# A change to a kernel

A Trainium2 kernel in raw Bass. Each change is traced through the code before it is run; then its result is given, and at the end why.

## The inputs

From the reference program:

~~~python
D_MODEL = 1024
BATCH = 1
SEQ = 256
DEPTH = 2
DEC_BATCH = 1
DEC_SEQ = 64
PAST_LEN = 256
CHUNK = 64
D_PLE = 256
N_ATT = (DEPTH + 1) // 2
N_REC = DEPTH // 2
HEAD_DIM = 64
FOX_HEADS = 8
Q_BLOCK = 128
SWA_HEADS = 8
SWA_KV_HEADS = 2
SWA_GROUP = SWA_HEADS // SWA_KV_HEADS
WINDOW = 128
WINDOW_CHUNKS = WINDOW // CHUNK
ML_HEADS = 4
ML_QK = 128
ML_V = 256
D_FF = 4096
CONV_W = 3
EPS = 1e-6
NEG = -1e30
ATT_SIZES = (FOX_HEADS * HEAD_DIM, FOX_HEADS * HEAD_DIM, FOX_HEADS * HEAD_DIM, FOX_HEADS, SWA_HEADS * HEAD_DIM, SWA_KV_HEADS * HEAD_DIM, SWA_KV_HEADS * HEAD_DIM)
REC_SIZES = (ML_HEADS * ML_QK, ML_HEADS * ML_QK, ML_HEADS * ML_V, ML_HEADS, ML_HEADS, ML_HEADS * ML_V)
ATT_IN = 3 * FOX_HEADS * HEAD_DIM + FOX_HEADS + SWA_HEADS * HEAD_DIM + 2 * SWA_KV_HEADS * HEAD_DIM
REC_IN = 2 * ML_HEADS * ML_QK + 2 * ML_HEADS * ML_V + 2 * ML_HEADS
ATT_OUT = (FOX_HEADS + SWA_HEADS) * HEAD_DIM
REC_OUT = ML_HEADS * ML_V
~~~

The reference program's inputs, by name, type and shape:

~~~text
x_prompt: float32 [1, 256, 1024]
x_sample: float32 [1, 64, 1024]
p_prompt: float32 [2, 1, 256, 256]
p_sample: float32 [2, 1, 64, 256]
cache_fox_k: float32 [1, 1, 256, 8, 64]
cache_fox_v: float32 [1, 1, 256, 8, 64]
cache_fox_logf: float32 [1, 1, 256, 8]
cache_swa_k: float32 [1, 1, 128, 2, 64]
cache_swa_v: float32 [1, 1, 128, 2, 64]
state_mlstm_c: float32 [1, 1, 4, 128, 256]
state_mlstm_n: float32 [1, 1, 4, 128]
state_mlstm_m: float32 [1, 1, 4]
state_ffn_conv: float32 [2, 1, 2, 4096]
ln_mix_pre: float32 [2, 1024]
ln_mix_post: float32 [2, 1024]
ln_ffn_pre: float32 [2, 1024]
ln_ffn_post: float32 [2, 1024]
w_att_in: float32 [1, 1024, 2312]
fox_fb: float32 [1, 8]
swa_sink: float32 [1, 8]
w_att_out: float32 [1, 1024, 1024]
w_rec_in: float32 [1, 1024, 3080]
rec_ig_b: float32 [1, 4]
rec_fg_b: float32 [1, 4]
rec_norm: float32 [1, 1024]
w_rec_out: float32 [1, 1024, 1024]
w_ffn_up: float32 [2, 1024, 8192]
ffn_conv_w: float32 [2, 3, 4096]
ffn_conv_b: float32 [2, 4096]
w_ffn_down: float32 [2, 4096, 1024]
w_ple: float32 [2, 256, 1024]
w_ple_gate: float32 [2, 1024, 1024]
~~~

## The kernel

This version passes the check below. Parts that the changes do not touch are left out, as marked.

~~~python
from contextlib import ExitStack
import concourse.bass as bass
from concourse import mybir
ACT = mybir.ActivationFunctionType
ALU = mybir.AluOpType
F32 = mybir.dt.float32
F32R = mybir.dt.float32r
X = mybir.AxisListType.X
P = 128
D = 1024
KT = D // P
TP, TS = 256, 64
T = TP + TS
FF = 4096
FT = FF // P
# ... lines 16 to 18 left out
MH, DK, DV = 4, 128, 256
EPS = 1e-6
NEG = -1e30
R = 4
# ... lines 23 to 29 left out
UNITS, at = {}, 0
for l, n_in in ((0, len(ATT_COLS)), (1, len(REC_COLS))):
    for name, n in ((f"in{l}", n_in), (f"out{l}", 8), (f"ple_a{l}", 1), (f"up{l}", 2 * FT), (f"down{l}", FT), (f"ple_b{l}", 1), (f"gate{l}", 8)):
        UNITS[name] = at
        at += n
N_UNITS = at
AHEAD = 3
# ... lines 37 to 66 left out
def group_order():
# ... lines 68 to 81 left out
    for l in range(2):
        if l:
            for e in recurrent_events():
                if e[0] == "unit":
# ... lines 86 to 97 left out
        ple = [(f"ple{l}", i) for i in range(8)]
        o += [("Cp", h) for h in range(MH)] + ple[0:4] if l else ple[0:4]
        o += [(f"up{l}", i) for i in range(2 * FT)]
        o += [(f"down{l}", i) for i in range(8)] + ple[4:8]
        o += [(f"gate{l}", i) for i in range(8)]
    return o
GROUPS = {key: n for n, key in enumerate(group_order())}
assert len(GROUPS) == len(group_order())
def group_banks():
    fixed = {("pt_e", 7): 4, ("pt_o", 7): 5, ("pt_s", 7): 6}
# ... lines 108 to 113 stand in the diff
        b = fixed.get(key)
        if b is None:
            k = int(key[0] in upper)
            b = 4 * k + turn[k] % 4
            turn[k] += 1
        banks.append(b)
        previous.append(last.get(b))
        last[b] = n
    return banks, previous
BANKS, PREVIOUS = group_banks()
NORMS = {f"{stage}{l}": 4 * l + i for l in range(2) for i, stage in enumerate(("mixpre", "mixpost", "ffnpre", "ffnpost"))}
DIRECT = 2
WHOLE = tuple(stage for stage in NORMS if not stage.startswith("ffnpost"))
ADDED = {stage: range(DIRECT + 1 if stage.startswith("ffnpre") else 1, KT if stage in WHOLE else KT - 1) for stage in NORMS}
def added(stage, n):
    return sum(len(ADDED[s]) for s in NORMS if NORMS[s] < NORMS[stage]) + n
def eights(stage, j):
    return 8 * (NORMS[stage] // 2) + j + 1
def encoder_step(nc, I, O):
    ctx = ExitStack()
    with ctx:
# ... lines 135 to 137 left out
        def sem(name):
            if name not in made:
                made[name] = ctx.enter_context(nc.semaphore(name))
            return made[name]
        ARENA = 2 * FT * T * 4
        arena = sb("arena", [P, ARENA // 4])
        nc_at = nc.alloc_sbuf_tensor_at
        base = nc.sbuf_base - ARENA
# ... lines 146 to 200 left out
        Y = scratch("Y", [P, 2, 3, DV])
# ... lines 202 to 204 left out
        G = scratch("G", [P, T])
# ... lines 206 to 211 left out
        hH = sb("hH", [P, KT, T], F32R)
        hL = sb("hL", [P, KT, T], F32R)
        mix = sb("mix", [P, KT, T])
        sqb = sb("sqb", [P, KT, T])
        raw = sb("raw", [P, R, D])
        wh = sb("wh", [P, R, D], F32R)
        wl = sb("wl", [P, R, D], F32R)
        gp = sb("gp", [P, 2, T + 4])
        cv = sb("cv", [P, 2, T + 2])
        us = sb("us", [P, 2, T])
        fb = sb("fb", [P, 2, T])
        obuf = fb
        lfz = [us[0:8, 0, :], us[0:8, 1, :], fb[0:8, 0, :]]
        zi, zf, zl, lf1 = us[0:4, 0, :], us[0:4, 1, :], fb[0:4, 0, :], fb[0:4, 1, :]
        Brow, mu = cv[0:4, 0, 0:T], cv[0:4, 1, 0:T]
        Frow = cv[:].rearrange("p s t -> p (s t)")[0:8, 0:TP + PAST + TS]
        rstd = sb("rstd", [P, T])
        PC = sb("PC", [P, 2, P])
        NC = sb("NC", [P, 2, P])
        cs = sb("cs", [P, 4, FT])
        peH = sb("peH", [P, 4, T], F32R)
        peL = sb("peL", [P, 4, T], F32R)
        wnH = sb("wnH", [P, KT, 8], F32R)
        wnL = sb("wnL", [P, KT, 8], F32R)
        wide0 = sb("wide0", [P, KT, 40], F32R)
        ple_a = sb("ple_a", [P, 2, T])
        ident = sb("ident", [P, P])
        ones = sb("ones", [P, P])
        cst = sb("cst", [P, 6])
        mark = sb("mark", [1, 1])
        ms = sb("ms", [P, 3])
        rcol = sb("rcol", [P, 3])
# ... lines 244 to 249 stand in the diff
        def gid(name, i=0):
            return GROUPS[name, i]
        def gbank(g):
            return bank[BANKS[g]]
        def done(g):
            return bank_done[BANKS[g]]
        READ = {}
        def read_by(name, signal, n, earlier=0):
            for i in range(n):
# ... lines 259 to 265 left out
        for l in range(2):
# ... lines 267 to 272 left out
            for i in range(2 * FT):
                READ[gid(f"up{l}", i)] = (("us" if i % 2 else "gp") + str(l), i // 2 + 1)
# ... lines 275 to 286 left out
        for gi in range(len(GROUPS)):
# ... lines 288 to 290 left out
        def bank_free(eng, g):
            if PREVIOUS[g] is not None:
                name, value = READ[PREVIOUS[g]]
                eng.wait_ge(sem(name), value)
        def bank_full(eng, g, it=0):
            signal, value = FULL[g]
            eng.wait_ge(signal, value + it)
        def x_added(eng, stage, j):
            eng.wait_ge(sem("x_vector"), KT * (NORMS[stage] // 2) + j + 1)
        def add_squares(eng, ops, stage, tiles=range(KT)):
            base = ADDED[stage][0] - 1
            for n, j in enumerate(ADDED[stage]):
                if j not in tiles:
                    continue
                eng.wait_ge(sem("sq"), 8 * NORMS[stage] + j + 1)
                if n:
                    eng.wait_ge(sem("sq_added"), added(stage, n))
                ops.tensor_tensor(sqb[:, base, :], sqb[:, base, :], sqb[:, j, :], ALU.add).then_inc(sem("sq_added"), 1)
# ... lines 309 to 313 left out
        def _(sp):
            def load(u):
                if u >= R:
                    sp.wait_ge(lo_ready, u - R + 1)
                sp.dma_start(raw[:, u % R, :], I["weights"][u]).then_inc(raw_landed[u % R], 16)
            def looped_loads(u0, n):
                with sp.Fori(0, n // R) as it:
                    for s in range(R):
                        u = u0 + s
                        sp.wait_ge(lo_ready, it * R + (u - R + 1))
                        src = I["weights"][bass.ds(it * R + u, 1)].rearrange("a p c -> (a p) c")
                        sp.dma_start(raw[:, u % R, :], src).then_inc(raw_landed[u % R], 16)
# ... lines 326 to 332 left out
            def first_loads():
# ... lines 334 to 337 left out
                sp.dma_start(bcol[:], I["bias"]).then_inc(sem("ld_bias"), 16)
# ... lines 339 to 365 left out
        def _(pool):
# ... lines 367 to 369 left out
            def link(ins):
                n[0] += 1
                ins.then_inc(ch, 1)
# ... lines 373 to 394 left out
            g.memset(gp[:], 0.0).then_inc(sem("const2"), 1)
# ... lines 396 to 403 left out
            for l in range(2):
                if l == 0:
                    def spread_queries(s):
                        pool.wait_ge(sem("in_read0"), 3 + s if s < 4 else 7 + 3 * (s - 4))
                        tile = 4 + s if s < 4 else s - 4
                        g.tensor_copy(QB[0:64, s, 0:64], mix[0:64, tile, TP:T]).then_inc(sem("queries"), 1)
                        g.tensor_copy(QB[64:128, s, 64:128], mix[64:128, tile, TP:T]).then_inc(sem("queries"), 1)
                    pool.wait_ge(sem("PT_zero"), 1)
                    pool.wait_ge(sem("in_read0"), 1)
                    for group in range(2):
                        for half in range(2):
                            g.tensor_copy(kdup[64 * half:64 * half + 64, group, :], kplain[64 * group:64 * group + 64, :]).then_inc(sem("keys_doubled"), 1)
# ... lines 416 to 432 left out
                else:
# ... lines 434 to 456 left out
                    for e in recurrent_events():
                        if e[0] == "W":
# ... lines 459 to 461 left out
                            g.tensor_tensor(mix[:, h, TP:T], mix[:, h, TP:T], sdec[:, h, :], ALU.mult).then_inc(sem("q_scaled"), 1)
                        elif e[0] == "Y":
                            h = e[1]
                            pool.wait_ge(sem("Yvar"), h + 1)
                            g.tensor_tensor(yf["w"][:, h % 2, :], yf["v"][:, h % 2, :], cst[:, 2:5], ALU.pow).then_inc(sem("Yroot"), 1)
# ... lines 467 to 479 left out
                def ffn_round(it):
                    for s in range(2):
                        pool.wait_ge(sem(f"gelu{l}"), it * 2 + (s + 1))
                        pool.wait_ge(sem(f"us{l}"), it * 2 + (s + 1))
# ... lines 484 to 493 left out
                pool.wait_ge(sem(f"f{l}"), FT)
# ... lines 495 to 498 left out
        def _(pe):
            mmul = nc.tensor.matmul
            trans = nc.tensor.transpose
            def block3(u, k, out, rh, rl, first, last, end):
                a, b = wh[:, u % R, k * P:(k + 1) * P], wl[:, u % R, k * P:(k + 1) * P]
                mmul(out, a, rh[:, k, :], start=first, stop=False)
                mmul(out, a, rl[:, k, :], start=False, stop=False)
                m = mmul(out, b, rh[:, k, :], start=False, stop=last)
                if end:
                    m.then_inc(unit_used, 1)
            def unit(u, out, rh, rl, first=True, last=True, hook=None, it=0, ks=range(8)):
                if 0 in ks:
                    pe.wait_ge(lo_ready, it + (u + 1))
                for k in ks:
                    if hook:
                        hook(k)
                    block3(u, k, out, rh, rl, first and k == 0, last and k == 7, k == 7)
            def ahead(us, gs, rh, rl, hi_wait, lo_wait, summed=None):
                for k in range(8):
# ... lines 518 to 524 stand in the diff
                            pe.wait_ge(lo_ready, u + 1)
                        for w in (wh, wl):
                            mmul(gbank(gi)[:, 0:T], w[:, u % R, k * P:(k + 1) * P], rh[:, k, :], start=w is wh and k == 0, stop=False)
                    lo_wait(k)
                    for u, gi in zip(us, gs):
# ... lines 530 to 549 stand in the diff
                    m = trans(bank[5][:, tokens], rcol[:, t:t + 1].to_broadcast([P, P]), ident[:])
                m.then_inc(sem("rms_rows"), 1)
            def rms_at(stage, at):
                return lambda k: spread_rms(stage) if k == at else None
            pe.wait_ge(sem("const"), 1)
            pe.wait_ge(sem("const_step"), 3)
            for i in range(WARM):
                mmul(bank[7][:, 0:P], ones[:], ident[:], start=True, stop=True)
            def first_units():
                out = [gbank(gid("in0", i))[:, 0:T] for i in range(FIRST)]
                def hi_hi(i, k):
                    if k == 0:
                        bank_free(pe, gid("in0", i))
                        pe.wait_ge(hi_ready, i + 1)
                    pe.wait_ge(sem("h_hi"), k + 1)
                    mmul(out[i], wh[:, i, k * P:(k + 1) * P], hH[:, k, :], start=k == 0, stop=False)
                def lo_hi(i, k):
                    if k == 0:
                        pe.wait_ge(lo_ready, i + 1)
                    mmul(out[i], wl[:, i, k * P:(k + 1) * P], hH[:, k, :], start=False, stop=False)
                def hi_lo(i, k):
                    pe.wait_ge(sem("h_lo"), k + 1)
                    m = mmul(out[i], wh[:, i, k * P:(k + 1) * P], hL[:, k, :], start=False, stop=k == 7)
                    if k == 7:
                        m.then_inc(unit_used, 1)
# ... lines 575 to 619 left out
            def out_block(l, i, at):
                gi, u = gid(f"out{l}", i), UNITS[f"out{l}"] + i
                pe.wait_ge(sem(f"o_lo{l}"), at + 1)
                if at == 0:
                    bank_free(pe, gi)
                    pe.wait_ge(lo_ready, u + 1)
# ... lines 626 to 754 left out
            def input_recurrent():
                for e in recurrent_events():
                    name, a = e[0], e[1:]
                    if name == "unit":
                        if a[0] == 0:
                            ahead([UNITS["in1"], UNITS["in1"] + 1], [gid("in1", 0), gid("in1", 1)], hH, hL, *prenorm_waits("mixpre1"))
# ... lines 761 to 775 left out
                    elif name == "spread":
# ... lines 777 to 781 left out
                        mmul(gbank(gi)[:, 0:T], selM[:, h:h + 1].to_broadcast([P, P]), NM[:], start=True, stop=True).then_inc(done(gi), 1)
                    elif name == "W":
# ... lines 784 to 790 left out
                        mmul(b[:, 384:448], k[:, T - P:T], q[:, TP:T], start=True, stop=True).then_inc(done(gi), 1)
# ... lines 792 to 814 left out
                        pe.wait_ge(sem("P"), h + 1)
# ... lines 816 to 827 left out
                    elif name == "Cs":
# ... lines 829 to 832 left out
                        mmul(gbank(gi)[:, 0:DV + 1], Kg[:, h, 2, :], Vaug[:, h, 2, :], start=True, stop=True).then_inc(done(gi), 1)
# ... lines 834 to 842 left out
            for l in range(2):
# ... lines 844 to 854 left out
                def ple_blocks(first, end):
                    for i in range(first, end):
                        gi = gid(f"ple{l}", i)
                        bank_free(pe, gi)
                        u = UNITS[f"ple_{'ab'[i // 4]}{l}"]
                        pe.wait_ge(lo_ready, u + 1)
                        out = gbank(gi)[:, 0:T]
                        for k in range(2):
                            c = k * 512 + (i % 4) * P
                            a, b = wh[:, u % R, c:c + P], wl[:, u % R, c:c + P]
                            mmul(out, a, peH[:, 2 * l + k, :], start=k == 0, stop=False)
                            mmul(out, a, peL[:, 2 * l + k, :], start=False, stop=False)
                            m = mmul(out, b, peH[:, 2 * l + k, :], start=False, stop=k == 1)
                        m.then_inc(unit_used if i % 4 == 3 else done(gi), 1)
                if l == 1:
                    pe.wait_ge(sem("C_new"), MH)
                if l == 1:
                    prompt_state(0)
                    stats(f"mixpost{l}")
                    prompt_state(1)
                    spread_rms(f"mixpost{l}")
                    prompt_state(2)
                    prompt_state(3)
                    ple_blocks(0, 4)
                else:
                    ple_blocks(0, 1)
                    stats(f"mixpost{l}")
                    ple_blocks(1, 2)
# ... lines 883 to 896 stand in the diff
                for i in range(8):
                    gi = gid(f"down{l}", i)
                    bank_free(pe, gi)
                    for q in range(4):
                        unit(u0 + 4 * i + q, gbank(gi)[:, 0:T], FH[:, 8 * q:8 * q + 8, :], FL[:, 8 * q:8 * q + 8, :], q == 0, q == 3,
                             hook=(lambda k: pe.wait_ge(sem(f"f_lo{l}"), 8 * q + k + 1)) if i == 0 else None)
                stats(f"ffnpost{l}")
                ple_blocks(4, 5)
                spread_rms(f"ffnpost{l}")
                ple_blocks(5, 8)
                u0 = UNITS[f"gate{l}"]
                ahead(range(u0, u0 + AHEAD), [gid(f"gate{l}", i) for i in range(AHEAD)], OH, OL,
                      lambda k: pe.wait_ge(sem("xs_hi"), 8 * l + k + 1), lambda k: pe.wait_ge(sem("xs_lo"), 8 * l + k + 1))
                for i in range(AHEAD, 8):
                    gi = gid(f"gate{l}", i)
                    bank_free(pe, gi)
                    unit(u0 + i, gbank(gi)[:, 0:T], OH, OL)
        @block.scalar
        def _(act):
            A = nc.scalar.activation
            act.dma_start(NC[:], I["norms"]).then_inc(sem("ld_norms"), 16)
            def hi(u, it=None):
                if it is None:
                    if u >= N_UNITS:
                        return
                    act.wait_ge(raw_landed[u % R], 16 * (u // R + 1))
                    if u >= R:
                        act.wait_ge(unit_used, u - R + 1)
                else:
# ... lines 926 to 934 stand in the diff
                A(hH[:, j, :], xT[:, j, :], ACT.Copy, scale=NC[:, l, col + j:col + j + 1]).then_inc(sem("h_hi"), 1)
                A(sqb[:, j, :], xT[:, j, :], ACT.Square).then_inc(sem("sq"), 1)
            def tok_copy(name, i):
                gi = gid(name, i)
                b = gbank(gi)
                bank_full(act, gi)
                dst, c = (Stok, P) if i == 0 else (Vtok, (i - 1) * P)
                A(dst[:, :, c:c + P], b[:, 0:3 * P].rearrange("p (t c) -> p t c", c=P), ACT.Copy).then_inc(sem(f"{name}_read"), 1)
            def weights(s):
                b = s % 2
                for i, (_, _, c, w) in enumerate(pieces(s)):
                    act.wait_ge(sem("s_moved"), 5 * s + i + 1)
                    A(S_sb[:, b, c:c + w], S_sb[:, b, c:c + w], ACT.Exp, scale=-1.0, bias=nmax[:, b, i:i + 1],
# ... lines 948 to 951 left out
            def pt_copy(s):
# ... lines 953 to 956 left out
                A(PTe[:], gbank(gi)[:, 0:384], ACT.Copy).then_inc(sem("pt_e"), 1)
# ... lines 958 to 961 left out
                A(PTs[TS:P, n * P:(n + 1) * P], gbank(gi)[TS:P, n * P:(n + 1) * P], ACT.Copy).then_inc(sem("pt_s"), 1)
            def o_hi(s):
                gi = gid("o", s)
                bank_full(act, gi)
                A(OH[:, K_ORDER[s], :], gbank(gi)[:, 0:T], ACT.Copy).then_inc(sem("o_hi0"), 1)
            def input_attention():
# ... lines 968 to 970 left out
                for j in range(KT):
                    act.wait_ge(sem(f"ld_x{j // 2}"), 16)
                    A(hH[:, j, :], xT[:, j, :], ACT.Copy, scale=NC[:, 0, 64 + j:65 + j]).then_inc(sem("h_hi"), 1)
# ... lines 974 to 978 left out
                for j in range(KT):
                    A(sqb[:, j, :], xT[:, j, :], ACT.Square).then_inc(sem("sq"), 1)
# ... lines 981 to 987 left out
                A(wnH[:], wnr[:, 1], ACT.Copy).then_inc(sem("narrow_hi"), 1)
                for r0 in range(0, P, 32):
                    ins = A(selR[r0:r0 + 8, :], ident[0:8, 0:8], ACT.Copy)
                ins.then_inc(sem("sel"), 1)
                act.wait_ge(sem("sel"), 1)
                A(selS[:], selR[0:40, :].bitcast(F32).unsqueeze(2).to_broadcast([40, NH, 64]), ACT.Copy).then_inc(sem("sel"), 1)
                hi(6)
                hi(7)
                for name, i in attention_events():
                    if name == "u":
                        hi(i + R)
                    elif name == "S":
                        weights(i)
                        if i == 0:
                            act.wait_ge(sem("ld_pe"), 16)
                            A(peH[:].rearrange("p a t -> p (a t)"), pef[:].rearrange("p a t -> p (a t)"), ACT.Copy).then_inc(sem("pe_hi"), 1)
                    elif name == "PT":
                        pt_copy(i)
                        if i == 1:
                            act.wait_ge(sem("lf_abs"), 1)
                            A(lfz[1], lfz[1], ACT.Exp, scale=-1.0).then_inc(sem("lf_exp"), 1)
                            act.wait_ge(sem("lf_exp"), 1)
                            A(lfz[1], lfz[1], ACT.Ln, bias=cst[0:8, 1:2]).then_inc(sem("lf_ln"), 1)
                        elif i == 2:
                            act.wait_ge(sem("Frow"), 1)
                            A(FrowR[0:8, :], Frow, ACT.Copy)
                            A(FrowR[64:72, :], Frow, ACT.Copy).then_inc(sem("Frow_hi"), 1)
                    elif name == "vt":
                        tok_copy(name, i)
                    elif name == "narrow":
                        gi = gid("narrow0", 0)
                        bank_full(act, gi)
                        A(lfz[1], gbank(gi)[32:40, 0:T], ACT.Copy).then_inc(sem("z_parts"), 1)
                    elif name == "o":
                        o_hi(i)
            def input_recurrent():
                u0 = UNITS["in1"]
                act.wait_ge(sem("M_zero"), 1)
                for i, (part, c) in enumerate(((wnH, 0), (wnH, 4), (wnL, 0), (wnL, 4))):
                    ins = A(wide[:, :, 32 * i:32 * i + 4], part[:, :, c:c + 4].bitcast(F32), ACT.Copy)
                ins.then_inc(sem("wide"), 1)
                A(selM[0:4, :], ident[0:4, 0:4], ACT.Copy)
                A(selM[32:36, :], ident[0:4, 0:4], ACT.Copy).then_inc(sem("sel_M"), 1)
                for e in recurrent_events():
# ... lines 1032 to 1034 left out
                    elif name == "unit":
                        i = a[0]
                        hi(u0 + i + R)
                        if i == 3:
                            act.wait_ge(sem("lf_abs"), 2)
                            A(zl, zl, ACT.Exp, scale=-1.0).then_inc(sem("lf_exp"), 1)
                            act.wait_ge(sem("lf_exp"), 2)
                            A(zl, zl, ACT.Ln, bias=cst[0:4, 1:2]).then_inc(sem("lf_ln"), 1)
                        elif i == 4:
                            act.wait_ge(sem("mu_ready"), 1)
                            A(NM[0:4, :], mu, ACT.Copy, scale=-1.0).then_inc(sem("mu_hi"), 1)
# ... lines 1046 to 1049 left out
                    elif name == "rows":
                        act.wait_ge(sem("rows_read"), 1)
                        A(tokG[:, 0:2, 32:36], tokG[:, 0:2, 32:36], ACT.Exp, scale=-1.0)
                        A(tokG[TS:P, 2, 32:36], tokG[TS:P, 2, 32:36], ACT.Exp, scale=-1.0).then_inc(sem("m_scales"), 1)
                    elif name == "narrow":
                        gi = gid("narrow1", 0)
                        bank_full(act, gi)
                        for part, dst in ((32, zf), (96, zl), (64, zi)):
                            ins = A(dst, gbank(gi)[part:part + 4, 0:T], ACT.Copy)
                        ins.then_inc(sem("z_parts"), 1)
                    elif name == "spread":
# ... lines 1061 to 1065 left out
                        A(sdec[:, h, :], gbank(gi)[:, TP:T], ACT.Exp, bias=m0[:, h:h + 1]).then_inc(sem("sdec"), 1)
                        for t, (c, w) in enumerate(((0, TP), (TP, P), (384, TS))):
                            rows = TURNED[t][1]
                            ins = A(Dm[rows, h, c:c + w], Dm[rows, h, c:c + w], ACT.Exp, bias=tokG[rows, t, h:h + 1])
                        ins.then_inc(sem("D"), 1)
                    elif name == "ktok":
# ... lines 1072 to 1074 left out
                        act.wait_ge(sem("D"), h + 1)
                        for t, last in enumerate((TP - 1, 383, 447)):
                            rows = TURNED[t][1]
                            ins = A(Kg[rows, h, t, :], gbank(gi)[rows, t * P:(t + 1) * P], ACT.Copy, scale=Dm[rows, h, last:last + 1])
                        ins.then_inc(sem("Kg"), 1)
                    elif name == "vtok":
# ... lines 1081 to 1083 left out
                        A(Vaug[:, h, 0:2, 0:DV], gbank(gi)[:, :].rearrange("p (t c) -> p t c", t=2), ACT.Copy).then_inc(sem("vtok_read"), 1)
                        gi = gid("vtok", 2 * h + 1)
                        bank_full(act, gi)
                        A(Vaug[TS:P, h, 2, 0:DV], gbank(gi)[TS:P, 0:DV], ACT.Copy).then_inc(sem("vtok_read"), 1)
# ... lines 1088 to 1096 left out
                    elif name == "heads":
                        for v in range(2):
                            j = 2 * a[0] + v
                            act.wait_ge(sem("mo_f"), j + 1)
                            A(OH[:, j, :], obuf[:, v, :], ACT.Copy).then_inc(sem("o_hi1"), 1)
            for l in range(2):
# ... lines 1103 to 1106 left out
                for i in range(8):
                    gi = gid(f"out{l}", i)
                    bank_full(act, gi)
                    A(sqb[:, i, :], gbank(gi)[:, 0:T], ACT.Square).then_inc(sem("sq"), 1)
                    A(mix[:, i, :], gbank(gi)[:, 0:T], ACT.Copy, scale=NC[:, l, 72 + i:73 + i]).then_inc(sem("mixed"), 1)
                    hi(UNITS[f"out{l}"] + i + R)
                    if i == 6:
                        table(ACT.Sqrt)
                root(f"mixpost{l}")
                def prompt_state(h):
                    gi = gid("Cp", h)
                    bank_full(act, gi)
                    A(Cp[:, h, :], gbank(gi)[:, 0:DV + 1], ACT.Copy).then_inc(sem("Cp"), 1)
                def ple_copy(i):
                    gi = gid(f"ple{l}", i)
                    bank_full(act, gi)
                    A(ple_a[:, i, :] if i < 2 else sqb[:, i, :], gbank(gi)[:, 0:T], ACT.Copy).then_inc(sem("ple_sb"), 1)
                if l == 1:
                    for h in range(2):
                        prompt_state(h)
                else:
                    ple_copy(0)
                    ple_copy(1)
                for j in range(KT):
                    if l == 1 and j == 1:
                        prompt_state(2)
# ... lines 1133 to 1149 stand in the diff
                    for s in range(2):
                        if s or not first:
                            hi(u0 + 2 * s + R, it)
                        act.wait_ge(sem(f"gp{l}"), it * 2 + (s + 1))
                        j = it * 2 + s
                        A(cv[:, s, :], gp[:, s, 2:T + 4], ACT.Identity, scale=PC[:, l, bass.ds(j + 64, 1)],
                          bias=PC[:, l, bass.ds(j + 96, 1)]).then_inc(sem(f"cv{l}"), 1)
                        act.wait_ge(sem(f"conv{l}"), it * 4 + (2 * s + 2))
                        A(cv[:, s, :], cv[:, s, :], ACT.Gelu_apprx_tanh).then_inc(sem(f"gelu{l}"), 1)
                        if s or not first:
                            hi(u0 + 2 * s + 1 + R, it)
                        act.wait_ge(sem(f"f{l}"), it * 2 + (s + 1))
                        A(FH[:, bass.ds(j, 1), :].rearrange("p a t -> p (a t)"), fb[:, s, :], ACT.Copy).then_inc(sem(f"f_hi{l}"), 1)
                ffn_round(0, True)
                with act.Fori(1, FT // 2) as it:
                    ffn_round(it)
                u0 = UNITS[f"down{l}"]
                for i in range(8):
                    for q in range(4):
                        if q == 3:
                            gi = gid(f"down{l}", i)
                            bank_full(act, gi)
                            A(sqb[:, i, :], gbank(gi)[:, 0:T], ACT.Square).then_inc(sem("sq"), 1)
                            A(mix[:, i, :], gbank(gi)[:, 0:T], ACT.Copy, scale=NC[:, l, 88 + i:89 + i]).then_inc(sem("ffn_mixed"), 1)
# ... lines 1174 to 1178 left out
                def x_hi(i):
                    x_added(act, f"ffnpost{l}", i)
                    A(OH[:, i, :], xT[:, i, :], ACT.Copy).then_inc(sem("xs_hi"), 1)
# ... lines 1182 to 1199 left out
                if l == 0:
                    act.wait_ge(sem("x_out0"), 8)
                    prenorm(1, 7, 64)
                    table(ACT.Sqrt)
        @block.vector
        def _(dve):
            V = nc.vector
            def lo(u, it=None):
                if it is None:
                    if u >= N_UNITS:
                        return
                    dve.wait_ge(hi_ready, u + 1)
                else:
                    dve.wait_ge(hi_ready, it * 4 + (u + 1))
                V.tensor_tensor(wl[:, u % R, :], raw[:, u % R, :], wh[:, u % R, :].bitcast(F32), ALU.subtract).then_inc(lo_ready, 1)
            def prenorm_lo(stage, l, j, col):
                dve.wait_ge(sem("h_hi"), eights(stage, j))
                V.scalar_tensor_tensor(out=hL[:, j, :], in0=xT[:, j, :], scalar=NC[:, l, col + j:col + j + 1],
                                       in1=hH[:, j, :].bitcast(F32), op0=ALU.mult, op1=ALU.subtract).then_inc(sem("h_lo"), 1)
            def inverse_root(stage):
                dve.wait_ge(sem("root"), NORMS[stage] + 1)
                V.reciprocal(rcol[:], ms[:]).then_inc(sem("rcol"), 1)
            def rms_rows(stage):
                dve.wait_ge(sem("rms_rows"), NORMS[stage] + 1)
                V.tensor_copy(rstd[:], bank[5][:, 0:T]).then_inc(sem("rstd"), 1)
                dve.wait_ge(sem("rstd"), NORMS[stage] // 2 + 1)
            def postnorm(stage, low, lag, between):
                if 0 in between:
                    lo(between[0])
                dve.wait_ge(sem("rms_rows"), NORMS[stage] + 1)
                k0 = KT * (NORMS[stage] // 2)
                for j in range(KT):
                    V.tensor_tensor(mix[:, j, :], mix[:, j, :], bank[5][:, 0:T], ALU.mult).then_inc(sem("post_vector"), 1)
                    dve.wait_ge(sem("post_vector"), k0 + j + 1)
                    V.tensor_tensor(xT[:, j, :], xT[:, j, :], mix[:, j, :], ALU.add).then_inc(sem("x_vector"), 1)
                    if j + 1 in between and j + 1 < KT:
                        lo(between[j + 1])
                    if j >= lag:
                        low(j - lag)
                for j in range(KT - lag, KT):
                    low(j)
                lo(between[KT])
            def scaled(l, i, dst, rows=slice(0, P), factor=None, src_rows=None, last=True, name=None):
                sr = src_rows or rows
                src = gbank(gid(name or f"in{l}", i))[sr, 0:T]
                if factor is None:
                    ins = V.tensor_tensor(dst, src, rstd[sr, :], ALU.mult)
                else:
                    ins = V.scalar_tensor_tensor(out=dst, in0=src, scalar=factor, in1=rstd[sr, :], op0=ALU.mult, op1=ALU.mult)
                if last:
                    ins.then_inc(sem(f"in_read{l}"), 1)
                return ins
            def narrow_rows(z):
# ... lines 1253 to 1257 left out
                V.tensor_tensor(z[0], z[0], rstd[0:8, :], ALU.mult).then_inc(s, 1)
# ... lines 1259 to 1262 left out
                V.scalar_tensor_tensor(out=z[1], in0=z[0], scalar=-1.0, in1=z[0], op0=ALU.mult, op1=ALU.max).then_inc(sem("lf_abs"), 1)
# ... lines 1264 to 1294 left out
            def normalise(s):
# ... lines 1296 to 1303 left out
                for i, (_, _, c, w) in enumerate(pieces(s)):
                    V.tensor_scalar(S_sb[:, b, c:c + w], S_sb[:, b, c:c + w], ainv[:, b, i:i + 1], None, ALU.mult).then_inc(sem("p_ready"), 1)
# ... lines 1306 to 1315 left out
            def input_attention():
                def h_low(j):
                    dve.wait_ge(sem("h_hi"), j + 1)
                    V.scalar_tensor_tensor(out=hL[:, j, :], in0=xT[:, j, :], scalar=NC[:, 0, 64 + j:65 + j], in1=hH[:, j, :].bitcast(F32),
                                           op0=ALU.mult, op1=ALU.subtract).then_inc(sem("h_lo"), 1)
# ... lines 1321 to 1332 left out
                V.tensor_scalar(nsink5[:].rearrange("p a b -> p (a b)"), sink5[:].rearrange("p a b -> p (a b)"), -1.0, None, ALU.mult).then_inc(sem("sinks"), 1)
# ... lines 1334 to 1409 left out
            def running_rows():
# ... lines 1411 to 1416 left out
                for c, n in ((0, TP), (TP, TS)):
                    V.tensor_tensor_scan(out=Brow[:, c:c + n], data0=one.to_broadcast([4, n]), data1=lf1[:, c:c + n], initial=0.0,
                                         op0=ALU.mult, op1=ALU.add).then_inc(step, 1)
# ... lines 1420 to 1423 left out
                for c, n, first in ((0, TP, 0.0), (TP, TS, bcol[0:4, 3:4])):
                    ins = V.tensor_tensor_scan(out=mu[:, c:c + n], data0=one.to_broadcast([4, n]), data1=G[0:4, c:c + n], initial=first,
                                               op0=ALU.mult, op1=ALU.max)
                ins.then_inc(sem("mu_ready"), 1)
                dve.wait_ge(sem("mu_ready"), 1)
                V.tensor_tensor(G[32:36, :], Brow, mu, ALU.add).then_inc(sem("rows_ready"), 1)
            def input_recurrent():
                st = sem("y_step")
                ns = [0]
                def link(ins):
                    ns[0] += 1
                    ins.then_inc(st, 1)
                    dve.wait_ge(st, ns[0])
                u0 = UNITS["in1"]
# ... lines 1438 to 1444 left out
                def head_norm(h):
# ... lines 1446 to 1448 left out
                    for t in range(3):
# ... lines 1450 to 1452 left out
                        ins = V.tensor_scalar(den[rows, t:t + 1], gbank(gi)[rows, DV:DV + 1], -1.0, tokG[rows, t, 32 + h:33 + h], ALU.mult, ALU.max)
                    link(ins)
                    for t in range(3):
                        rows = TURNED[t][1]
                        ins = V.tensor_tensor(den[rows, t:t + 1], gbank(gid("Y", 3 * h + t))[rows, DV:DV + 1], den[rows, t:t + 1], ALU.max)
# ... lines 1458 to 1462 left out
                def head_scale(h):
# ... lines 1464 to 1467 left out
                    for t in range(3):
                        rows = TURNED[t][1]
                        V.tensor_scalar(Y[rows, b, t, :], gbank(gid("Y", 3 * h + t))[rows, 0:DV], f[rows, t:t + 1], None, ALU.mult).then_inc(sem("Yn"), 1)
                for e in recurrent_events():
                    name, a = e[0], e[1:]
                    if name == "unit":
# ... lines 1474 to 1485 left out
                        if i == 4:
                            dve.wait_ge(sem("mu_hi"), 1)
                            V.scalar_tensor_tensor(out=NM[32:36, :], in0=mu, scalar=-1.0, in1=NM[0:4, :].bitcast(F32),
                                                   op0=ALU.mult, op1=ALU.subtract).then_inc(sem("mu_split"), 1)
# ... lines 1490 to 1499 left out
                    elif name == "spread":
# ... lines 1501 to 1504 left out
                        V.tensor_tensor(Dm[:, h, TP:448], gbank(gi)[:, P:T], MT[:, TP:448], ALU.add).then_inc(sem("D_raw"), 1)
                    elif name == "W":
                        h = a[0]
                        gi = gid("W", h)
                        dve.wait_ge(sem("D"), h + 1)
# ... lines 1510 to 1513 left out
                        V.tensor_tensor(Pm[TS:P, h % 2, 384:448], gbank(gi)[TS:P, 384:448], Dm[TS:P, h, 384:448], ALU.mult).then_inc(sem("P"), 1)
# ... lines 1515 to 1518 left out
                    elif name == "Cs":
# ... lines 1520 to 1522 left out
                        V.scalar_tensor_tensor(out=C[:, h, :], in0=C[:, h, :], scalar=sdec[:, h, TS - 1:TS], in1=gbank(gi)[:, 0:DV + 1],
                                               op0=ALU.mult, op1=ALU.add).then_inc(sem("C_new"), 1)
                    elif name == "heads":
                        h = a[0]
                        dve.wait_ge(sem("og"), 2 * h + 2)
                        for v in range(2):
# ... lines 1529 to 1531 left out
                            V.scalar_tensor_tensor(out=obuf[:, v, :], in0=gbank(gi)[:, 0:T], scalar=NC[:, 1, 96 + j:97 + j],
                                                   in1=sig[:, j, :], op0=ALU.mult, op1=ALU.mult).then_inc(sem("mo_f"), 1)
                        for v in range(2):
                            j = 2 * h + v
                            dve.wait_ge(sem("o_hi1"), j + 1)
                            V.tensor_tensor(OL[:, j, :], obuf[:, v, :], OH[:, j, :].bitcast(F32), ALU.subtract).then_inc(sem("o_lo1"), 1)
            for l in range(2):
                if l == 0:
                    input_attention()
                else:
                    input_recurrent()
                for i in range(7):
                    lo(UNITS[f"out{l}"] + i + R)
# ... lines 1545 to 1553 stand in the diff
                def ffn_round(it, first=False):
# ... lines 1555 to 1565 stand in the diff
                            lo(u0 + 2 * s + R, it)
                        dve.wait_ge(sem(f"cv{l}"), it * 2 + (s + 1))
                        for tap in (1, 0):
                            V.scalar_tensor_tensor(out=cv[:, s, :], in0=gp[:, s, tap:tap + T + 2], scalar=PC[:, l, bass.ds(j + 32 * tap, 1)],
                                                   in1=cv[:, s, :], op0=ALU.mult, op1=ALU.add).then_inc(sem(f"conv{l}"), 1)
# ... lines 1571 to 1577 stand in the diff
                        V.tensor_tensor(FL[:, bass.ds(j, 1), :].rearrange("p a t -> p (a t)"), fb[:, s, :],
                                        FH[:, bass.ds(j, 1), :].rearrange("p a t -> p (a t)").bitcast(F32), ALU.subtract).then_inc(sem(f"f_lo{l}"), 1)
                dve.wait_ge(sem("ld_taps"), 16)
                ffn_round(0, True)
                with dve.Fori(1, FT // 2) as it:
                    ffn_round(it)
                for i in range(31):
                    lo(UNITS[f"down{l}"] + i + R)
                inverse_root(f"ffnpost{l}")
                dve.wait_ge(sem("ffn_mixed"), 8 * l + 8)
# ... lines 1588 to 1590 left out
                u = UNITS[f"gate{l}"]
                postnorm(f"ffnpost{l}", x_lo, 1, {1: u + 2, 8: u + 3})
                for i in range(8):
# ... lines 1594 to 1597 left out
                    else:
                        dve.wait_ge(sem("ple_sb"), 6 * l + (i + 1 if i < 2 else i - 1))
                        ple = ple_a[:, i, :] if i < 2 else sqb[:, i, :]
                    V.tensor_tensor(sgb[:, i % 2, :], sgb[:, i % 2, :], ple, ALU.mult).then_inc(sem("sg"), 1)
# ... lines 1602 to 1615 left out
def kernel(**inputs):
# ... lines 1617 to 1624 left out
    for l in range(2):
        w_in, cols, w_out = (a["w_att_in"], ATT_COLS, a["w_att_out"]) if l == 0 else (a["w_rec_in"], REC_COLS, a["w_rec_out"])
        up, down, ple, gate = a["w_ffn_up"][l], a["w_ffn_down"][l], a["w_ple"][l], a["w_ple_gate"][l]
# ... lines 1628 to 1635 left out
        both = np.concatenate([prompt, sample], axis=0).T
# ... lines 1637 to 1645 left out
    bias = np.zeros((8, 4), np.float32)
# ... lines 1647 to 1653 left out
        for half in range(2):
# ... lines 1655 to 1669 left out
    ins = {name: nc.dram_tensor(f"in_{name}", v.shape, F32, kind="ExternalInput").ap() for name, v in laid.items()}
# ... lines 1671 to 1689 left out
~~~

## The check

Each version is built for the chip and then run in the instruction-level simulator with its race detector on. The run must end, and the outputs must be finite and agree with the reference within bounds. A version can fail by a data race, a semaphore race, a deadlock, NaN or inf, wrong values, a read of memory that it has not written, or a refusal by the build. The simulator fills memory that was never written with NaN and refuses most reads of bytes that still belong to an earlier tile. The race detector takes semaphore waits and drains, with what follows from them, as order. Queue order serves between TensorE's matmuls and transposes, except in the row-tile case below; on another engine it does not order a compute instruction's write after an earlier compute instruction's read, whatever the distance. It also counts as data races, when nothing orders them, two engines on one PSUM bank and 32-partition quadrant, reads included; two matmuls from different row tiles of one tiling mode into one bank and quadrant; and two Pool instructions in which different Q7 cores both read or both write the same 16 partitions, the cores being counted from each operand's start partition. A wait on an engine's compute instruction covers its earlier compute instructions. Most reads of SBUF or PSUM bytes last written under another tensor's name are refused, padding included.

## Change 1, to the kernel above

~~~diff
--- before.py
+++ after.py
@@ -108,6 +108,7 @@
     fixed.update({("o", s): 7 for s in range(8)})
     fixed.update({("in0", 4): 6, ("in0", 5): 7})
     fixed.update({(f"ple{l}", i): 4 + i for l in range(2) for i in (2, 3)})
+    fixed.update({(f"up{l}", 0): 4 for l in range(2)})
     upper = ("rows", "spread", "W", "Y", "Cs")
     banks, turn, last, previous = [], [0, 0], {}, []
     for n, key in enumerate(group_order()):
@@ -244,6 +245,8 @@
         bcol = sb("bcol", [8, 4])
         sgb = us
         bank = [ctx.enter_context(nc.psum_tensor(f"bank{i}", [P, 512], F32)) for i in range(8)]
+        def sums_bank(stage):
+            return gbank(gid(f"up{stage[-1]}", 4)) if stage.startswith("ffnpre") else bank[4]
         raw_landed = [sem(f"raw_landed{i}") for i in range(R)]
         hi_ready, lo_ready, unit_used = sem("hi_ready"), sem("lo_ready"), sem("unit_used")
         bank_done = [sem(f"bank_done{i}") for i in range(8)]
@@ -518,7 +521,7 @@
                     hi_wait(k)
                     if summed and 2 <= k < DIRECT + 2:
                         pe.wait_ge(sem("sq"), 8 * NORMS[summed] + k - 1)
-                        tile_sums(k - 2, k == 2)
+                        tile_sums(summed, k - 2, k == 2)
                     for u, gi in zip(us, gs):
                         if k == 0:
                             bank_free(pe, gi)
@@ -530,20 +533,60 @@
                         m = mmul(gbank(gi)[:, 0:T], wh[:, u % R, k * P:(k + 1) * P], rl[:, k, :], start=False, stop=k == 7)
                         if k == 7:
                             m.then_inc(unit_used, 1)
+            def ahead_four(us, gs, rh, rl, hi_wait, lo_wait, lag, summed=None):
+                out = [gbank(gi)[:, 0:T] for gi in gs]
+                def high(n, k):
+                    mmul(out[n], wh[:, us[n] % R, k * P:(k + 1) * P], rh[:, k, :], start=k == 0, stop=False)
+                def low(n, k):
+                    m = mmul(out[n], wh[:, us[n] % R, k * P:(k + 1) * P], rl[:, k, :], start=False, stop=n < 2 and k == 7)
+                    if n < 2 and k == 7:
+                        m.then_inc(unit_used, 1)
+                for k in range(8):
+                    hi_wait(k)
+                    if summed and 2 <= k < DIRECT + 2:
+                        pe.wait_ge(sem("sq"), 8 * NORMS[summed] + k - 1)
+                        tile_sums(summed, k - 2, k == 2)
+                    for n in range(2):
+                        if k == 0:
+                            bank_free(pe, gs[n])
+                            pe.wait_ge(lo_ready, us[n] + 1)
+                        high(n, k)
+                        mmul(out[n], wl[:, us[n] % R, k * P:(k + 1) * P], rh[:, k, :], start=False, stop=False)
+                    if k == 0:
+                        bank_free(pe, gs[2])
+                        pe.wait_ge(hi_ready, us[2] + 1)
+                    high(2, k)
+                    lo_wait(k)
+                    for n in range(3):
+                        low(n, k)
+                    if k >= lag:
+                        if k == lag:
+                            bank_free(pe, gs[3])
+                            pe.wait_ge(hi_ready, us[3] + 1)
+                        high(3, k - lag)
+                        low(3, k - lag)
+                for k in range(8 - lag, 8):
+                    high(3, k)
+                    low(3, k)
+            def weights_low(u, gi, rh):
+                pe.wait_ge(lo_ready, u + 1)
+                for k in range(8):
+                    m = mmul(gbank(gi)[:, 0:T], wl[:, u % R, k * P:(k + 1) * P], rh[:, k, :], start=False, stop=k == 7)
+                m.then_inc(unit_used, 1)
             def prenorm_waits(stage):
                 return [lambda k: pe.wait_ge(sem("h_hi"), eights(stage, k)), lambda k: pe.wait_ge(sem("h_lo"), eights(stage, k))]
-            def tile_sums(j, first, last=False):
+            def tile_sums(stage, j, first, last=False):
                 for t, c in enumerate((0, P, T - P)):
-                    m = mmul(bank[4][:, t:t + 1], sqb[:, j, c:c + P], ones[:, 0:1], start=first and t == 0, stop=last, skip_group_check=True)
+                    m = mmul(sums_bank(stage)[:, t:t + 1], sqb[:, j, c:c + P], ones[:, 0:1], start=first and t == 0, stop=last, skip_group_check=True)
                 if last:
                     m.then_inc(sem("sq_sum"), 1)
             def stats(stage):
                 base = ADDED[stage][0] - 1
                 pe.wait_ge(sem("sq_added"), added(stage, len(ADDED[stage])))
-                tile_sums(base, base == 0, stage in WHOLE)
+                tile_sums(stage, base, base == 0, stage in WHOLE)
                 if stage not in WHOLE:
                     pe.wait_ge(sem("sq"), 8 * NORMS[stage] + KT)
-                    tile_sums(KT - 1, False, True)
+                    tile_sums(stage, KT - 1, False, True)
             def spread_rms(stage):
                 pe.wait_ge(sem("rcol"), NORMS[stage] + 1)
                 for t, (tokens, _) in enumerate(TURNED):
@@ -883,14 +926,18 @@
                     spread_rms(f"mixpost{l}")
                     ple_blocks(2, 4)
                 u0, g0 = UNITS[f"up{l}"], gid(f"up{l}", 0)
-                ahead(range(u0, u0 + AHEAD), range(g0, g0 + AHEAD), hH, hL,
-                      *prenorm_waits(f"ffnpre{l}"), summed=f"ffnpre{l}")
+                bank_free(pe, g0 + 4)
+                ahead_four(range(u0, u0 + 4), range(g0, g0 + 4), hH, hL, *prenorm_waits(f"ffnpre{l}"), lag=3, summed=f"ffnpre{l}")
                 stats(f"ffnpre{l}")
-                bank_free(pe, g0 + 3)
-                unit(u0 + 3, gbank(g0 + 3)[:, 0:T], hH, hL, hook=rms_at(f"ffnpre{l}", 5))
-                with pe.Fori(1, FT // 2) as it:
+                weights_low(u0 + 2, g0 + 2, hH)
+                spread_rms(f"ffnpre{l}")
+                weights_low(u0 + 3, g0 + 3, hH)
+                for s in range(4, 8):
+                    bank_free(pe, g0 + s)
+                    unit(u0 + s, gbank(g0 + s)[:, 0:T], hH, hL)
+                with pe.Fori(2, FT // 2) as it:
                     for s in range(4):
-                        gi = g0 + s
+                        gi = g0 + 4 + s
                         pe.wait_ge(sem(("us" if s % 2 else "gp") + str(l)), it * 2 + (s // 2 - 1))
                         unit(u0 + s, gbank(gi)[:, 0:T], hH, hL, it=it * 4)
                 u0 = UNITS[f"down{l}"]
@@ -926,9 +973,17 @@
                     act.wait_ge(raw_landed[u % R], it * 16 + 16 * (u // R + 1))
                     act.wait_ge(unit_used, it * 4 + (u - R + 1))
                 A(wh[:, u % R, :], raw[:, u % R, :], ACT.Copy).then_inc(hi_ready, 1)
+            def hi_half(u, half):
+                c = slice(512 * half, 512 * half + 512)
+                if half == 0:
+                    act.wait_ge(raw_landed[u % R], 16 * (u // R + 1))
+                    act.wait_ge(unit_used, u - R + 1)
+                ins = A(wh[:, u % R, c], raw[:, u % R, c], ACT.Copy)
+                if half:
+                    ins.then_inc(hi_ready, 1)
             def root(stage):
                 act.wait_ge(sem("sq_sum"), NORMS[stage] + 1)
-                A(ms[:], bank[4][:, 0:3], ACT.Sqrt, scale=1.0 / D, bias=cst[:, 5:6]).then_inc(sem("root"), 1)
+                A(ms[:], sums_bank(stage)[:, 0:3], ACT.Sqrt, scale=1.0 / D, bias=cst[:, 5:6]).then_inc(sem("root"), 1)
             def table(function):
                 A(mark[:], mark[:], function)
             def prenorm(l, j, col):
@@ -1133,17 +1188,17 @@
                         prompt_state(3)
                     if l == 1 and j in (2, 3):
                         ple_copy(j - 2)
-                    if j == 5:
-                        hi(UNITS[f"ple_a{l}"] + R)
                     x_added(act, f"mixpost{l}", j)
                     prenorm(l, j, 80)
+                    if j in (1, 2):
+                        hi_half(UNITS[f"ple_a{l}"] + R, j - 1)
                 act.wait_ge(sem("scratch_out"), l + 1)
                 u0 = UNITS[f"up{l}"]
                 def ffn_round(it, first=False):
                     if first:
                         act.wait_ge(sem("ld_taps"), 16)
+                        hi(u0 + R)
                         root(f"ffnpre{l}")
-                        hi(u0 + R)
                     table(ACT.Gelu_apprx_tanh)
                     if first:
                         hi(u0 + 1 + R)
@@ -1545,9 +1600,10 @@
                 add_squares(dve, V, f"mixpost{l}", (7,))
                 inverse_root(f"mixpost{l}")
                 dve.wait_ge(sem("mixed"), 8 * l + 8)
-                postnorm(f"mixpost{l}", lambda j: prenorm_lo(f"ffnpre{l}", l, j, 80), 1, {1: UNITS[f"out{l}"] + 7 + R, 8: UNITS[f"ple_a{l}"] + R})
+                postnorm(f"mixpost{l}", lambda j: prenorm_lo(f"ffnpre{l}", l, j, 80), 1, {8: UNITS[f"up{l}"] + 2})
+                lo(UNITS[f"up{l}"] + 3)
+                lo(UNITS[f"up{l}"] + R)
                 inverse_root(f"ffnpre{l}")
-                lo(UNITS[f"up{l}"] + R)
                 rms_rows(f"ffnpre{l}")
                 dve.wait_ge(sem("scratch_out"), l + 1)
                 u0, g0 = UNITS[f"up{l}"], gid(f"up{l}", 0)
@@ -1555,11 +1611,12 @@
                     for s in range(2):
                         j = it * 2 + s
                         ga, gu = g0 + 2 * s, g0 + 2 * s + 1
+                        gate_bank, up_bank = [gbank(g + (0 if first else 4)) for g in (ga, gu)]
                         hist = NC[:, l, 0:64].rearrange("p (r j) -> p r j", r=2)[:, :, bass.ds(j, 1)].rearrange("p r j -> p (r j)")
                         V.tensor_copy(gp[:, s, 258:260], hist)
                         bank_full(dve, ga, it * 4)
-                        V.tensor_tensor(gp[:, s, 2:258], gbank(ga)[:, 0:TP], rstd[:, 0:TP], ALU.mult)
-                        V.tensor_tensor(gp[:, s, 260:324], gbank(ga)[:, TP:T], rstd[:, TP:T], ALU.mult).then_inc(sem(f"gp{l}"), 1)
+                        V.tensor_tensor(gp[:, s, 2:258], gate_bank[:, 0:TP], rstd[:, 0:TP], ALU.mult)
+                        V.tensor_tensor(gp[:, s, 260:324], gate_bank[:, TP:T], rstd[:, TP:T], ALU.mult).then_inc(sem(f"gp{l}"), 1)
                         if first and s == 0:
                             lo(u0 + 1 + R)
                         else:
@@ -1571,7 +1628,7 @@
                             if tap:
                                 dve.wait_ge(sem(f"conv{l}"), it * 4 + (2 * s + 1))
                         bank_full(dve, gu, it * 4)
-                        V.tensor_tensor(us[:, s, :], gbank(gu)[:, 0:T], rstd[:], ALU.mult).then_inc(sem(f"us{l}"), 1)
+                        V.tensor_tensor(us[:, s, :], up_bank[:, 0:T], rstd[:], ALU.mult).then_inc(sem(f"us{l}"), 1)
                         if s or not first:
                             lo(u0 + 2 * s + 1 + R, it)
                         dve.wait_ge(sem(f"f_hi{l}"), it * 2 + (s + 1))
~~~

### Trace

1. Hunks in order.
- `group_banks`: `up{l}` 0 is fixed to bank 4.
- `sums_bank`: the ffnpre sums move to the bank of up4; other stages keep bank 4.
- `ahead`: passes the stage to `tile_sums`.
- `ahead_four` and `weights_low` are new; `tile_sums` and `stats` take a stage.
- PE FFN: four units ahead, stats, low weights of unit 2, `spread_rms`, low weights of unit 3, four unrolled units, then `Fori(2, 16)` with `gi = g0 + 4 + s`.
- ACT: `hi_half` is new, `root` reads `sums_bank`, the ple_a+R conversion is split over j=1,2, and `hi(u0 + R)` precedes `root`.
- DVE: `lo` of up+2, up+3 and up+4 come after postnorm and before `inverse_root`; later rounds read banks of groups +4.

2. Bank table. The lower groups rotate by `turn[0] % 4`, and ple2, ple3 and now up0 are outside that rotation. With ple1 in bank t, up1, up2, up3, up4 get t+1, t+2, t+3, t (mod 4). Then up5..up7 get t+1..t+3, and up8 gets t again. Round 0 therefore uses banks 4, t+1, t+2, t+3. Every later round uses t, t+1, t+2, t+3, the banks of g0+4..g0+7. The loop's `gi = g0 + 4 + s` matches, and so does the DVE's `gbank(g + (0 if first else 4))`. In the last trip, it=15, groups 60..63 have the same banks.

3. Does the shift hurt later groups? Down, ple4..7, gate and layer 1 keep their sequence, so four-back predecessors stay the same away from up0. `PREVIOUS`, `BANKS` and `READ` are built from one table. The lines that build FULL are left out. Units signal completion only through `unit_used`, and the caller's `it * 4` offset agrees with a count of units.

4. Is the sums bank t free when sums begin? Its predecessor is ple1, which ACT copies. `bank_free(pe, g0 + 4)` stands before `ahead_four`. In layer 1 that copy is at ACT's j=3, and PE stalls until then. Does ACT need PE's new work to reach j=3? `hi_half` at j=1 waits `unit_used >= ple_a+1`, which ple block 3 supplies before the bank_free. Prompt states 2 and 3 were also issued earlier. There is no cycle.

5. Can up4 overwrite the sums before ACT reads them? ACT's `root` reads bank t and increments `root`; DVE waits for it and increments `rcol`; `spread_rms` waits for `rcol` on PE before unit u0+4 starts. The overwrite is ordered. Meanwhile `weights_low` of unit 2 writes bank t+2, so no PE write meets ACT's read in bank t.

6. Is bank 4 safe for up0? The mixpost sums lived there, and their root read is behind the `rcol` wait of `spread_rms(mixpost)`. The predecessor group is covered by `bank_free(pe, gs[0])`. DVE reads up0 after `bank_full`. The next sums in bank 4 are ffnpost's, after down units that waited `f_lo`, which DVE increments long after its first read. Layer 1's first upper group in bank 4 gets up0 as predecessor, with value `gp0` 1.

7. Accumulation flags. In the sums bank, k=2, t=0 has start=True and clears the bits; columns 1 and 2 then overwrite. Tiles 0 and 1 are summed at k=2,3, and stats adds tile 2, into which tiles 3..7 were folded. No other group opens in that bank. Units 0..3 each start once at their own k=0. Units 2 and 3 keep stop=False until `weights_low` ends them. Each unit gets high×high, high×low and low×high over all eight k. Unit 3 covers k=0..4 inside the loop (k-lag for k=3..7) and 5..7 afterwards, so none is missed or doubled. At k=3 it reads h tile 0, already awaited.

8. Weight slots. up+3 shares a slot with ple_a. `hi_half(...,0)` waits for `raw_landed` and `unit_used >= ple_a+1`; half 1 follows on ACT and alone increments `hi_ready`. PE waits `hi_ready >= up+4` before unit 3, which covers both halves. up+2 was converted in the out loop at i=7, and PE waits `hi_ready >= up+3`. The split slices are 0:512 and 512:1024, together the full 1024.

9. Does the moved order deadlock? PE in `ahead_four` needs `lo_ready` only for up0 and up1. The DVE out loop, i=5 and 6, gives those (units out+9 and out+10). The load of up+3 needs lo of ple_a, given at i=4. PE therefore reaches k=7 using h tiles and `hi_ready` up+4. It increments `unit_used` for u0 and u0+1 in order. ACT's `hi(u0 + R)` needs `unit_used >= u0+1`, already given before stats. Its load needs lo of u0. DVE's `lo(up+4)` waits for that hi, then `inverse_root` follows. Stats needs `sq_added`; no ffnpre adds stand on DVE between postnorm and inverse_root, and the Pool lines that would add them are left out. The waits form no printed cycle.

10. wl writes. lo(up+2) waits `hi_ready` up+3, whose hi waited for out7 used. lo(up+3) is similarly behind ple_a used, and lo(up+4) behind u0 used. The lo increments stay in unit order: +2, +3, +4, then u0+1+R. Raw reload still waits for `lo_ready`.

11. Unrolled units 4..7. Unit 5 needs lo of u0+5, made in the first round at s=0 after gp, and its predecessor up1 needs `us` 1. Unit 6: hi(u0+6) needs `unit_used >= u0+3`, from `weights_low` of unit 2; predecessor up2 needs `gp` 2. Unit 7: hi needs u0+4, and up3 needs `us` 2. All producers precede on PE. Loop it=2: s=0 waits gp≥3, and up4's READ is 4//2+1=3. s=3 waits us≥4, and up7 gives 7//2+1=4. At it=15, s=0 waits 29, which equals up56's 28+1.

12. Bank 5: `spread_rms(ffnpre)` writes after `rcol`, which DVE increments after its postnorm reads of bank 5. That closes the reuse, and `rms_rows` then reads after `rms_rows` is signalled.

13. Weighing. The riskiest new access is up4's write over the ffnpre sums in bank t, closed by `pe.wait_ge(sem("rcol"), ...)` in `spread_rms`. Next is the write of the sums over ple1, closed by `bank_free(pe, g0 + 4)`. Counts, banks and waits agree, with a little risk left in the omitted FULL and Pool lines. The forecast is a pass.

Verdict before the run: it passes the check (chance of passing: 87 in 100).

### Result

The version passed the check. It also gave the right result on a Trainium2 chip.

## Why change 1 passed

A near version failed with a data race:

~~~text
PsumBankConflict: PSUM bank conflict (core 0): PE WRITE(bank4) and the earlier DVE READ(bank4) both use PSUM bank 4, partitions 0-31, and nothing orders them: the earlier instruction is DVE instruction #242 and engine PE is only synchronized with DVE instructions through #241.
Prior Instruction I-7832 : DVE TensorTensor out=[dt.float32@mix_set+960:[[2560, 128], [1, 320]]] in=[dt.float32@mix_set+960:[[2560, 128], [1, 320]], dt.float32@bank4_set+128:[[512, 128], [1, 320]]] op=AluOpType.mult  update:S[post_vector]++1
[cut]
~~~

From that version to this one (the hunks that bear on the fault; 3 others are left out):

~~~diff
--- before.py
+++ after.py
@@ -109,5 +109,5 @@
     fixed.update({("in0", 4): 6, ("in0", 5): 7})
     fixed.update({(f"ple{l}", i): 4 + i for l in range(2) for i in (2, 3)})
-    fixed.update({(f"up{l}", 0): 5 for l in range(2)})
+    fixed.update({(f"up{l}", 0): 4 for l in range(2)})
     upper = ("rows", "spread", "W", "Y", "Cs")
     banks, turn, last, previous = [], [0, 0], {}, []
@@ -246,5 +246,6 @@
         sgb = us
         bank = [ctx.enter_context(nc.psum_tensor(f"bank{i}", [P, 512], F32)) for i in range(8)]
-        rms_bank = bank[4][:, P:P + T]
+        def sums_bank(stage):
+            return gbank(gid(f"up{stage[-1]}", 4)) if stage.startswith("ffnpre") else bank[4]
         raw_landed = [sem(f"raw_landed{i}") for i in range(R)]
         hi_ready, lo_ready, unit_used = sem("hi_ready"), sem("lo_ready"), sem("unit_used")
@@ -545,5 +546,5 @@
                     if summed and 2 <= k < DIRECT + 2:
                         pe.wait_ge(sem("sq"), 8 * NORMS[summed] + k - 1)
-                        tile_sums(k - 2, k == 2)
+                        tile_sums(summed, k - 2, k == 2)
                     for n in range(2):
                         if k == 0:
@@ -575,7 +576,7 @@
             def prenorm_waits(stage):
                 return [lambda k: pe.wait_ge(sem("h_hi"), eights(stage, k)), lambda k: pe.wait_ge(sem("h_lo"), eights(stage, k))]
-            def tile_sums(j, first, last=False):
+            def tile_sums(stage, j, first, last=False):
                 for t, c in enumerate((0, P, T - P)):
-                    m = mmul(bank[4][:, t:t + 1], sqb[:, j, c:c + P], ones[:, 0:1], start=first and t == 0, stop=last, skip_group_check=True)
+                    m = mmul(sums_bank(stage)[:, t:t + 1], sqb[:, j, c:c + P], ones[:, 0:1], start=first and t == 0, stop=last, skip_group_check=True)
                 if last:
                     m.then_inc(sem("sq_sum"), 1)
@@ -583,12 +584,12 @@
                 base = ADDED[stage][0] - 1
                 pe.wait_ge(sem("sq_added"), added(stage, len(ADDED[stage])))
-                tile_sums(base, base == 0, stage in WHOLE)
+                tile_sums(stage, base, base == 0, stage in WHOLE)
                 if stage not in WHOLE:
                     pe.wait_ge(sem("sq"), 8 * NORMS[stage] + KT)
-                    tile_sums(KT - 1, False, True)
+                    tile_sums(stage, KT - 1, False, True)
             def spread_rms(stage):
                 pe.wait_ge(sem("rcol"), NORMS[stage] + 1)
                 for t, (tokens, _) in enumerate(TURNED):
-                    m = trans(rms_bank[:, tokens], rcol[:, t:t + 1].to_broadcast([P, P]), ident[:])
+                    m = trans(bank[5][:, tokens], rcol[:, t:t + 1].to_broadcast([P, P]), ident[:])
                 m.then_inc(sem("rms_rows"), 1)
             def rms_at(stage, at):
@@ -926,4 +927,5 @@
                     ple_blocks(2, 4)
                 u0, g0 = UNITS[f"up{l}"], gid(f"up{l}", 0)
+                bank_free(pe, g0 + 4)
                 ahead_four(range(u0, u0 + 4), range(g0, g0 + 4), hH, hL, *prenorm_waits(f"ffnpre{l}"), lag=3, summed=f"ffnpre{l}")
                 stats(f"ffnpre{l}")
@@ -1283,5 +1285,5 @@
                 k0 = KT * (NORMS[stage] // 2)
                 for j in range(KT):
-                    V.tensor_tensor(mix[:, j, :], mix[:, j, :], rms_bank, ALU.mult).then_inc(sem("post_vector"), 1)
+                    V.tensor_tensor(mix[:, j, :], mix[:, j, :], bank[5][:, 0:T], ALU.mult).then_inc(sem("post_vector"), 1)
                     dve.wait_ge(sem("post_vector"), k0 + j + 1)
                     V.tensor_tensor(xT[:, j, :], xT[:, j, :], mix[:, j, :], ALU.add).then_inc(sem("x_vector"), 1)
~~~

The easiest break is between `postnorm("mixpost…")` on DVE, which reads the RMS rows from PSUM for eight tiles, and `ahead_four` on PE, which starts the ffnpre sums while those reads continue. In the near version both used bank 4: `rms_bank = bank[4][:, P:P + T]` and `mmul(bank[4][:, t:t + 1], …)`.

The message shows this: the DVE multiply reads `bank4_set+128` and `mix_set+960`, and 960 = 3 × 320, so it is tile 3. The PE instruction is cut from the message; it is likely the first `tile_sums` at k=2. PE has then waited for `h_hi` of tile 2 and `h_lo` of tile 1. The latter is the DVE instruction just before that multiply, which fits "through #241". Disjoint columns do not help. The rule, in the check's text and the Trainium skill's PSUM page, is one bank and quadrant.

Here the rows are in `bank[5][:, 0:T]`. The ffnpre sums use up4's bank through `sums_bank`, a lower bank freed by `bank_free(pe, g0 + 4)`. Group up0 is fixed to bank 4 instead of 5, so none of the early PE writes touches bank 5. PE's next write to bank 5 is in `spread_rms(f"ffnpre{l}")`, behind `rcol`, which DVE increments after the postnorm reads.

The trace in hindsight. The forecast was right. Step 2 (early units in banks 4, t+1, t+2, t+3) with steps 4, 6 and 12 decides it, but no step sets the early sums against the DVE's postnorm reads, the pair that failed nearby. Step 12 covers only the later `spread_rms` write, and step 13 names the up4 overwrite as riskiest. One slip, in step 1: "`lo` of up+2, up+3 and up+4 come after postnorm"; up+2 is postnorm's own last line, `lo(between[KT])`. The counts in steps 8, 9 and 11 recompute correctly. Step 3 rested on the left-out FULL lines and step 9 on left-out Pool adds; the pass settles both for the simulator, and the chip run gave the right result.

To carry over. When PE work is moved ahead into a phase where DVE still reads PSUM, list the bank of every early matmul, the small column sums included, and check it against the bank of each remaining read; disjoint columns of one bank do not separate them.
